# A change to a kernel

A Trainium2 kernel in raw Bass. Each change is traced through the code before it is run; then its result is given, and at the end why.

## The inputs

From the reference program:

~~~python
D_MODEL = 1024
BATCH = 1
SEQ = 256
DEPTH = 2
MEM_LEN = 256
BLK = 128
ROPE_THETA = 10000.0
EPS = 1e-6
NEG_INF = -1e30
A_HEADS = 8
A_KV_HEADS = 2
A_HEAD_DIM = 64
A_WINDOW = 128
B_HEADS = 8
B_Q_RANK = 256
B_KV_RANK = 128
B_NOPE = 64
B_ROPE = 32
B_V = 64
M_HEADS = 4
M_HEAD_DIM = 128
D_FF = 3584
N_EXPERTS = 8
TOP_K = 2
N_BRANCHES = 3
BRANCH_WIDTH = 512
IN_SIZES = (A_HEADS * A_HEAD_DIM,
            A_KV_HEADS * A_HEAD_DIM,
            A_KV_HEADS * A_HEAD_DIM,
            B_Q_RANK,
            B_KV_RANK,
            B_ROPE,
            M_HEADS * M_HEAD_DIM,
            N_BRANCHES * D_MODEL)
IN_WIDTH = 512 + 128 + 128 + 256 + 128 + 32 + 512 + 3 * 1024
kernel_name = "hybrid_gated_swa_mla_mem_moe_encoder"
_drawn_inputs = setup_inputs
def setup_inputs(seed: int = 0) -> dict:
    key = jax.random.key(seed)
    ks = jax.random.split(key, 24)
    n_dense = (DEPTH + 1) // 2
    n_moe = DEPTH // 2
    def w(k, shape, fan_in):
        return jax.random.normal(k, shape, jnp.float32) * (fan_in ** -0.5)
    def gain(k, shape):
        return 1.0 + 0.02 * jax.random.normal(k, shape, jnp.float32)
    x = jax.random.normal(ks[0], (BATCH, SEQ, D_MODEL), jnp.float32)
    mem = jax.random.normal(ks[1], (BATCH, MEM_LEN, D_MODEL), jnp.float32)
    positions = (jax.random.randint(ks[2], (BATCH, 1), 0, SEQ, dtype=jnp.int32)
                 + jnp.arange(SEQ, dtype=jnp.int32)[None, :])
    return {
        "x": x,
        "mem": mem,
        "positions": positions,
        "g_mix": gain(ks[3], (DEPTH, D_MODEL)),
        "w_in": w(ks[4], (DEPTH, D_MODEL, IN_WIDTH), D_MODEL),
        "g_q_lat": gain(ks[5], (DEPTH, B_Q_RANK)),
        "w_uq": w(ks[6], (DEPTH, B_Q_RANK, B_HEADS * (B_NOPE + B_ROPE)), B_Q_RANK),
        "g_kv_lat": gain(ks[7], (DEPTH, B_KV_RANK)),
        "w_ukv": w(ks[8], (DEPTH, B_KV_RANK, B_HEADS * (B_NOPE + B_V)), B_KV_RANK),
        "sink": 0.5 * jax.random.normal(ks[9], (DEPTH, A_HEADS), jnp.float32),
        "w_mem_kv": w(ks[10], (DEPTH, D_MODEL, 2 * M_HEADS * M_HEAD_DIM), D_MODEL),
        "w_branch": w(ks[11], (DEPTH, N_BRANCHES, BRANCH_WIDTH, D_MODEL), BRANCH_WIDTH),
        "w_out": w(ks[12], (DEPTH, D_MODEL, D_MODEL), D_MODEL),
        "g_ffn": gain(ks[13], (DEPTH, D_MODEL)),
        "w_gate_dense": w(ks[14], (n_dense, D_MODEL, D_FF), D_MODEL),
        "w_up_dense": w(ks[15], (n_dense, D_MODEL, D_FF), D_MODEL),
        "w_down_dense": w(ks[16], (n_dense, D_FF, D_MODEL), D_FF),
        "w_router": w(ks[17], (n_moe, D_MODEL, N_EXPERTS), D_MODEL),
        "w_gate_exp": w(ks[18], (n_moe, N_EXPERTS, D_MODEL, D_FF), D_MODEL),
        "w_up_exp": w(ks[19], (n_moe, N_EXPERTS, D_MODEL, D_FF), D_MODEL),
        "w_down_exp": w(ks[20], (n_moe, N_EXPERTS, D_FF, D_MODEL), D_FF),
        "g_mem": gain(ks[21], (D_MODEL,)),
        "g_final": gain(ks[22], (D_MODEL,)),
    }
def setup_inputs(seed=0):
    import zlib
    import numpy as np
    out = dict(_drawn_inputs(seed))
    spreads = {}
    factors = {'g_mix': 8.0,
     'g_q_lat': 8.0,
     'g_kv_lat': 3.746,
     'sink': 8.0,
     'g_mem': 8.0,
     'g_final': 7.991,
     'g_ffn': 3.373}
    for name, (base, spread) in spreads.items():
        noise = np.random.default_rng([zlib.crc32(name.encode()), seed]).standard_normal(out[name].shape)
        drawn = base * np.exp(spread * noise) if base else spread * noise
        out[name] = __import__('jax').numpy.asarray(drawn.astype(out[name].dtype))
    for name, factor in factors.items():
        out[name] = (out[name] * factor).astype(out[name].dtype)
    return out
~~~

## The kernel

This version passes the check below. Parts that the changes do not touch are left out, as marked.

~~~python
import math
from contextlib import ExitStack
import concourse.bass as bass
from concourse import mybir
F32 = mybir.dt.float32
F32R = mybir.dt.float32r
I32 = mybir.dt.int32
U32 = mybir.dt.uint32
ALU = mybir.AluOpType
ACT = mybir.ActivationFunctionType
AX = mybir.AxisListType
P = 128
TOK = 256
NT = TOK // P
D = 1024
KD = D // P
# ... lines 17 to 22 left out
D_FF = 3584
FF_GROUP = 512
GROUPS = D_FF // FF_GROUP
EXPERTS = 8
SLOTS = 128
# ... lines 28 to 38 left out
DEEP = 21
# ... lines 40 to 45 stand in the diff
assert PAIR_CHUNKS % RAW == 0 and PAIR_CHUNKS % SPLIT == 0
# ... lines 47 to 51 left out
class Tally:
    def __init__(self):
        self.count = {}
        self.events = {}
        self.body = None
    def add(self, name, key, n=1):
        self.count[name] = self.count.get(name, 0) + n
        self.events[name, key] = [self.count[name], 0, 1]
        if self.body is not None:
            self.body.append((name, key))
# ... lines 62 to 65 left out
        for name, key in self.body:
# ... lines 67 to 70 left out
    def after(self, name, key, it=0):
        base, per, _ = self.events[name, key]
        return base + it * per
    def last(self, name, key):
        base, per, times = self.events[name, key]
        return base + (times - 1) * per
    def before(self, name, key, it=0):
# ... lines 78 to 80 left out
def mixer_chunks(l):
    return ([("qa", l, c) for c in range(4)] + [("kvcq", l, c) for c in range(4)]
            + [("ckvkr", l, c) for c in range(2)] + [("qm", l, c) for c in range(4)]
            + [("uq", l, c) for c in range(2)] + [("ukv", l, 0)]
# ... lines 85 to 95 stand in the diff
    return [(tag, "D", g, c) for c in range(4)]
def build_tally():
    tl = Tally()
    areas, full_by, free_by, prior, latest = {}, {}, {}, {}, {}
    def psum(key, area, full=None, free=None):
        areas[key] = area
        if full is None:
            full = (f"psum_full{area}", key)
            tl.add(*full)
        if free is None:
            free = (f"psum_free{area}", key)
            tl.add(*free)
        full_by[key], free_by[key] = full, free
        prior[key], latest[area] = latest.get(area), key
    def split(key, area, full=None):
        psum(key, area, full)
        tl.add("hi_copied", key)
    tiles, experts_from = {}, [0]
    def chunks(keys):
        for key in keys:
# ... lines 116 to 139 left out
    for l in range(DEPTH):
# ... lines 141 to 163 left out
        for step in attention_steps():
# ... lines 165 to 213 left out
        else:
# ... lines 215 to 221 left out
            for half in range(2):
                areas["gather", half] = 3
                tl.add("hi_copied", ("gathered", "first", half))
                tl.add("psum_free3", ("gathered", "first", half))
# ... lines 226 to 259 stand in the diff
    return [("A", j) for j in range(4)] + [("B", j) for j in range(4)] + [("M", j) for j in range(2)]
def y_place(u):
    kind, j = attention_units()[u]
    return {"A": (j, 1), "B": (4 + j, 1), "M": (8 + 2 * j, 2)}[kind]
def attention_steps():
    gates = [(g, c) for g in range(6) for c in range(4)]
    n = len(attention_units())
    steps = []
    for u in range(n + 2):
        step = []
# ... lines 270 to 282 left out
def trunk_kernel(nc, A, inv_freq, out):
    tl, areas, full_by, free_by, prior, tiles = build_tally()
    units = attention_units()
    with ExitStack() as ctx:
        def sem(name):
            return ctx.enter_context(nc.semaphore(name))
        def sb_in(scope):
            def tensor(name, shape, dt=F32):
                line = 128 if math.prod(shape[1:]) >= 128 else 16
                return scope.enter_context(nc.sbuf_tensor(name, shape, dt, align_bytes=line))
            return tensor
        sb = sb_in(ctx)
# ... lines 295 to 303 left out
        ident = sb("ident", [P, P])
# ... lines 305 to 315 left out
        power = sb("power", [P, 4])
# ... lines 317 to 329 left out
        sb = sb_in(trunk)
# ... lines 331 to 333 left out
        normed = gates[:, 0:8, :].rearrange("p (t a) n -> p t (a n)", t=NT)
# ... lines 335 to 337 left out
        sb = sb_in(mixer)
# ... lines 339 to 341 left out
        sb = sb_in(attn)
# ... lines 343 to 354 left out
        sb = sb_in(rows)
# ... lines 356 to 360 left out
        sb = sb_in(attn)
# ... lines 362 to 369 left out
        sb = sb_in(mixing)
# ... lines 371 to 376 left out
        sb = sb_in(ffn)
# ... lines 378 to 385 left out
        mem_spill = [nc.dram_tensor(f"mem_spill{i}", (P, KD * TOK), F32, kind="Internal").ap() for i in range(2)]
        mixer.close()
        trunk.close()
        moe = ExitStack()
# ... lines 390 to 396 stand in the diff
        raw += [kM[:, l, :, :].rearrange("p h n -> p (h n)") for l in range(DEPTH)]
        raw += [vM[:, l, :, :].rearrange("p t n -> p (t n)") for l in range(DEPTH)]
        raw += in_gates + in_rows
# ... lines 400 to 412 stand in the diff
        logitsT = sb("logitsT", [EXPERTS, TOK])
        logits = sb("logits", [P, NT, EXPERTS])
# ... lines 415 to 420 left out
        hot = sb("hot", [P, 2, NT, EXPERTS])
# ... lines 422 to 429 stand in the diff
        slot_w = sb("slot_w", [P, 1])
        moe.close()
        ps = [ctx.enter_context(nc.psum_tensor(f"ps{a}", [P, CHUNK], F32)) for a in range(4)]
# ... lines 433 to 437 left out
        psum_full = [sem(f"psum_full{a}") for a in range(4)]
        psum_free = [sem(f"psum_free{a}") for a in range(4)]
        hi_copied = sem("hi_copied")
# ... lines 441 to 449 left out
        routing_constants = sem("routing_constants")
# ... lines 451 to 453 left out
        norm_done = sem("norm_done")
# ... lines 455 to 472 left out
        x_added = sem("x_added")
        silu_done = sem("silu_done")
        act_ready = sem("act_ready")
# ... lines 476 to 486 left out
        turns_ready = sem("turns_ready")
# ... lines 488 to 493 stand in the diff
                    "turns_ready": turns_ready, "x_added": x_added, "hT_split": hT_split}
        for a in range(4):
            counters[f"psum_full{a}"], counters[f"psum_free{a}"] = psum_full[a], psum_free[a]
        def wait_full(eng, key, it=0):
            name, event = full_by[key]
            eng.wait_ge(counters[name], tl.after(name, event, it))
# ... lines 500 to 503 left out
        def wait_free_in_loop(eng, key, it):
            a = areas[key]
            eng.wait_ge(psum_free[a], tl.before(f"psum_free{a}", key, it))
        def wait_read(eng, key, it=0):
            name, event = free_by[key]
            eng.wait_ge(counters[name], tl.after(name, event, it))
        def gathered_by(turn, half, name="psum_full3"):
            per_turn = tl.events[name, ("gathered", "next", half)][1]
            return turn * per_turn + tl.after(name, ("gathered", "first", half))
        def area(key):
            return ps[areas[key]]
        def chunk_no(key, it=0):
            return tl.before("chunk", key, it)
# ... lines 517 to 531 left out
        def chunk_source(key, it=0):
# ... lines 533 to 544 left out
            if kind == "uq":
                _, l, c = key
# ... lines 547 to 549 left out
            if kind == "gate":
                _, l, g, c = key
                n0 = COL_GATES + 512 * g
                return w_in[l, :, 2 * c:2 * c + 2, n0:n0 + 512]
            if kind == "branch":
                _, l, h, i, c = key
                return w_branch[l, i, :, 2 * c:2 * c + 2, 512 * h:512 * h + 512]
            if kind == "out":
                _, l, n, c = key
                return w_out[l, :, 2 * c:2 * c + 2, 512 * n:512 * n + 512]
            _, which, g, c = key
# ... lines 561 to 568 stand in the diff
                if which == "D":
# ... lines 570 to 574 left out
        def chunk_view(key, tile):
            kind = key[0]
            if kind == "ckvkr":
# ... lines 578 to 584 stand in the diff
            return {"ckvkr": 4 * (KV_RANK + B_ROPE), "uq": B_HEADS * B_QK}.get(key[0], CHUNK)
        opening = mem_chunks("memk", 0) + mem_chunks("memv", 0)
        late_k, late_v = mem_chunks("memk", 1), mem_chunks("memv", 1)
# ... lines 588 to 594 stand in the diff
        @block.sync
        def _(sp):
            def load(key, it=0, weights_of=None):
# ... lines 598 to 600 left out
                src = chunk_source(key, it if weights_of is None else weights_of)
                sp.dma_start(chunk_view(key, raw[tile(key)]), src).then_inc(chunk_loaded[tile(key)], 16)
            for t in range(NT):
                sp.dma_start(normed[:, t, :], A["mem"][0, P * t:P * (t + 1)]).then_inc(mem_loaded[t], 16)
# ... lines 605 to 650 left out
        def _(pool):
# ... lines 652 to 676 left out
            nc.gpsimd.affine_select(out=mask[:, 0, P:], in_=mask[:, 0, P:], compare_op=ALU.is_ge, fill=MASKED,
                                    base=0, pattern=[[-1, P]], channel_multiplier=1).then_inc(constants, 1)
            nc.gpsimd.affine_select(out=mask[:, 1, 0:P], in_=mask[:, 1, 0:P], compare_op=ALU.is_ge, fill=MASKED,
                                    base=0, pattern=[[1, P]], channel_multiplier=-1).then_inc(constants, 1)
            load_gain(1, A["g_mix"][0])
            for l in range(DEPTH):
                rstd_of(2 * l + 1)
                load_gain(2 * l + 2, A["g_ffn"][l])
                pool.wait_ge(chunk_used, tl.after("chunk", ("qa", l, 3)))
# ... lines 686 to 693 left out
                    nc.gpsimd.memset(zeros[:, :].bitcast(F32), 0.0).then_inc(zeros_ready, 1)
                else:
# ... lines 696 to 701 stand in the diff
                                   allow_small_or_imprecise_dtypes=True).then_inc(routing_constants, 1)
# ... lines 703 to 708 stand in the diff
            s = nc.scalar
            def hi_of(key, it=0):
                n = slot(key)
                w = chunk_width(key)
                loads, loads_per_turn, _ = tl.events[f"loaded{tile(key)}", key]
                eng.wait_ge(chunk_loaded[tile(key)], 16 * loads + it * (16 * loads_per_turn))
                if not isinstance(it, int) or n >= SPLIT:
                    eng.wait_ge(chunk_used, chunk_no(key, it) - SPLIT + 1)
                s.activation(whi[n % SPLIT][:, 0:w], raw[tile(key)][:, 0:w], ACT.Copy).then_inc(chunk_hi, 1)
            def copy_hi(key, dst, src, it=0):
                wait_full(eng, key, it)
                s.activation(dst, src, ACT.Copy).then_inc(hi_copied, 1)
# ... lines 721 to 922 left out
            s.activation(normed_hi[:, :, :], normed, ACT.Copy).then_inc(normed_hi_ready, 1)
            copy_out(("router",), logitsT[:, :], ps[2][0:EXPERTS, 0:TOK])
            eng.wait_ge(diff_ready, 1)
            s.activation(pair_e[:, :], pair_d[:, :], ACT.Exp).then_inc(ratio_ready, 1)
            eng.wait_ge(turns_ready, 1)
            turns = s.value_load(turns_i[0:1, 0:1], min_val=EXPERTS, max_val=2 * EXPERTS)
            def gathered_hi(turn):
                for half in range(2):
                    eng.wait_ge(psum_full[3], gathered_by(turn, half))
                    s.activation(xg_hi[:, 4 * half:4 * (half + 1), :].rearrange("p k n -> p (k n)"),
                                 ps[3][:, 512 * half:512 * (half + 1)], ACT.Copy).then_inc(hi_copied, 1)
            def turn_starts(turn):
                for key in moe_loop[0:AHEAD]:
                    hi_of(key, turn)
            s.activation(silu_m[:, 0:1], meansq[:, 0:1], ACT.Silu)
            turn_starts(0)
            gathered_hi(0)
            with s.Fori(0, turns) as e:
                done_m = [AHEAD]
                def upto(n):
                    for key in moe_loop[done_m[0]:n]:
# ... lines 944 to 972 stand in the diff
                cols = slice(512 * half, 512 * (half + 1))
                s.activation(y_out_hi[:, cols], ps[2][:, cols], ACT.Copy, scale=slot_w[:, 0:1]).then_inc(y_copied, 1)
            for t in range(NT):
                eng.wait_ge(x_added, tl.after("x_added", ("scatter", t), turns))
# ... lines 977 to 979 left out
        def _(eng):
            v = nc.vector
            steps = [0]
            def step(ins):
                steps[0] += 1
                ins.then_inc(dve_step, 1)
                eng.wait_ge(dve_step, steps[0])
# ... lines 987 to 992 left out
            def rest(key, lo, src, hi, it=0):
                eng.wait_ge(hi_copied, tl.after("hi_copied", key, it))
                v.tensor_tensor(lo, src, hi.bitcast(F32), ALU.subtract).then_inc(psum_free[areas[key]], 1)
# ... lines 996 to 1079 left out
            for l in range(DEPTH):
# ... lines 1081 to 1256 left out
                if l == 0:
# ... lines 1258 to 1291 left out
                    def add_down(t, half):
                        wait_full(eng, ("down", t, half))
                        cols = slice(512 * half, 512 * (half + 1))
                        v.tensor_tensor(x[:, t, cols], ps[2 + t][:, cols], x[:, t, cols], ALU.add).then_inc(x_added, 1)
# ... lines 1296 to 1301 left out
                        add_down(1, half)
# ... lines 1303 to 1309 stand in the diff
            step(v.max(top8[:, 1, :], logits[:, 1, :]))
# ... lines 1311 to 1318 left out
            v.tensor_tensor(routed[:, :, :], hot[:, 0, :, :], hot[:, 1, :, :], ALU.add).then_inc(masks_ready, 1)
# ... lines 1320 to 1330 left out
            step(v.tensor_tensor(both, both, routed[:, :, :].rearrange("p t e -> p (t e)"), ALU.mult))
            for turn in range(2):
# ... lines 1333 to 1339 stand in the diff
                ins = v.tensor_scalar(onehot_next[:, t, :], iotaS[:, :], cur_next[:, t:t + 1], None, ALU.is_equal)
            ins.then_inc(routed_sem, 1)
            step(v.tensor_scalar(turns_f[:, :], most[:, :], SLOTS + 0.5, float(EXPERTS), ALU.is_gt, ALU.mult))
            step(v.tensor_scalar(turns_f[:, :], turns_f[:, :], float(EXPERTS), None, ALU.add))
            v.tensor_copy(turns_i[:, :], turns_f[:, :]).then_inc(turns_ready, 1)
            for t in range(NT):
                v.tensor_copy(back[:, P * t:P * (t + 1)], ones[:, :])
            eng.wait_ge(turns_ready, 1)
            turns = v.value_load(turns_i[0:1, 0:1], min_val=EXPERTS, max_val=2 * EXPERTS)
            def slots_of(e):
                v.tensor_copy(cur_next[:, :], route[:, bass.ds(e, 1), :].rearrange("p a b -> p (a b)")).then_inc(picked, 1)
                eng.wait_ge(picked, e)
                for t in range(NT):
                    ins = v.tensor_scalar(onehot_next[:, t, :], iotaS[:, :], cur_next[:, t:t + 1], None, ALU.is_equal)
                ins.then_inc(routed_sem, 1)
            def gathered_lo(turn):
                for half in range(2):
                    part = slice(4 * half, 4 * (half + 1))
                    eng.wait_ge(hi_copied, gathered_by(turn, half, "hi_copied"))
                    v.tensor_tensor(xg_lo[:, part, :].rearrange("p k n -> p (k n)"), ps[3][:, 512 * half:512 * (half + 1)],
                                    xg_hi[:, part, :].rearrange("p k n -> p (k n)").bitcast(F32),
                                    ALU.subtract).then_inc(psum_free[3], 1)
            def y_rest(cols):
                v.scalar_tensor_tensor(y_out_lo[:, cols], ps[2][:, cols], slot_w[:, 0:1], y_out_hi[:, cols].bitcast(F32),
                                       ALU.mult, ALU.subtract).then_inc(y_split, 1)
            def add_scattered(e):
                for t in range(NT):
                    key = ("scatter", t)
                    wait_full(eng, key, e)
                    v.tensor_tensor(x[:, t, :], area(key)[:, :], x[:, t, :], ALU.add).then_inc(x_added, 1)
# ... lines 1370 to 1377 stand in the diff
                    for key in moe_loop[done_m[0]:n]:
                        lo_of(key, e)
                    done_m[0] = max(done_m[0], n)
                def moe_product(g):
# ... lines 1382 to 1411 stand in the diff
                y_rest(slice(512 * half, 512 * (half + 1)))
            add_scattered(turns)
            norm(5, x, x)
        @block.tensor
        def _(pe):
            mm = nc.tensor.matmul
            def three(o, w_hi, w_lo, a_hi, a_lo, start, stop, stationary):
                for i, (w, a) in enumerate(((w_hi, a_hi), (w_hi, a_lo), (w_lo, a_hi))):
                    lhsT, rhs = (w, a) if stationary else (a, w)
                    ins = mm(o, lhsT, rhs, start=start and i == 0, stop=stop and i == 2, skip_group_check=True)
                return ins
            def wait_chunk(key, it=0):
                pe.wait_ge(chunk_split, chunk_no(key, it) + 1)
                n = slot(key) % SPLIT
                return whi[n], wlo[n]
# ... lines 1427 to 1434 left out
            def moving_chunk(key, a_hi, a_lo, outs, blocks, width, first, last, it=0):
                hi, lo = wait_chunk(key, it)
                for kk in range(blocks):
                    w = slice(width * kk, width * (kk + 1))
                    for t, o in enumerate(outs):
                        ins = three(o, hi[:, w], lo[:, w], a_hi(kk, t), a_lo(kk, t),
                                    first and kk == 0, last and kk == blocks - 1, False)
                return ins
            def used(ins):
                ins.then_inc(chunk_used, 1)
# ... lines 1445 to 1741 left out
            def gather():
                for k in range(KD):
                    for t in range(NT):
                        for i, part in enumerate((normed_hi, normed_lo)):
                            ins = mm(ps[3][:, SLOTS * k:SLOTS * (k + 1)], part[:, t, P * k:P * (k + 1)],
                                     onehot_next[:, t, :], start=t == 0 and i == 0, stop=t == NT - 1 and i == 1)
                    if k % (KD // 2) == KD // 2 - 1:
                        ins.then_inc(psum_full[3], 1)
            def scatter(e, in_halves=False):
                pe.wait_ge(y_split, e + 1)
                for t in range(NT):
                    for half in range(2):
                        if in_halves and t == 0 and half == 1:
                            pe.wait_ge(y_split, e + 2)
                        w = slice(512 * half, 512 * (half + 1))
                        for i, part in enumerate((y_out_hi, y_out_lo)):
                            ins = mm(area(("scatter", t))[:, w], back[:, P * t:P * (t + 1)], part[:, w], start=i == 0, stop=i == 1)
                    ins.then_inc(psum_full[areas["scatter", t]], 1)
            keep_busy(8)
# ... lines 1761 to 1766 stand in the diff
            with nc.tensor.Fori(0, turns) as e:
                pe.wait_ge(psum_free[3], gathered_by(e, 0, "psum_free3"))
                def transposed_act(g):
# ... lines 1770 to 1817 stand in the diff
          "w_up_exp", "w_down_exp", "g_mem", "g_final"]
# ... lines 1819 to 1837 left out
~~~

## The check

Each version is built for the chip and then run in the instruction-level simulator with its race detector on. The run must end, and the outputs must be finite and agree with the reference within bounds. A version can fail by a data race, a semaphore race, a deadlock, NaN or inf, wrong values, a read of memory that it has not written, or a refusal by the build. The simulator fills memory that was never written with NaN and refuses most reads of bytes that still belong to an earlier tile.

## Change 1, to the kernel above

~~~diff
--- before.py
+++ after.py
@@ -40,6 +40,8 @@
 LATE = 3
 SPLIT = 4
 AHEAD = 2
+WIDE = 3
+ROWS_SPLIT = 4
 FFN_CHUNKS = 3 * GROUPS * 4
 PAIR_CHUNKS = 24
 assert FFN_CHUNKS % DEEP == 0 and FFN_CHUNKS % SPLIT == 0
@@ -85,11 +87,6 @@
             + [("gate", l, g, c) for g in range(6) for c in range(4)]
             + [("branch", l, h, i, c) for h in range(2) for i in range(BRANCHES) for c in range(2)]
             + [("out", l, n, c) for part in range(2) for n in range(2) for c in (2 * part, 2 * part + 1)])
-def group_order():
-    steps = [("GU", 0)]
-    for g in range(1, GROUPS):
-        steps += [("GU", g), ("D", g - 1)]
-    return steps + [("D", GROUPS - 1)]
 def group_chunks(tag, kind, g):
     if kind == "GU":
         return [(tag, "G", g, c) for c in range(4)] + [(tag, "U", g, c) for c in range(4)]
@@ -226,34 +223,39 @@
             experts_from[0] = tl.count["chunk"]
             tl.enter_loop()
             tl.add("routed", "onehot_next")
-            for kind, g in group_order():
-                last_chunk = chunks(group_chunks("moe", kind, g))
-                if kind == "GU":
-                    tl.add("silu_done", ("moe", g))
-                    tl.add("act_ready", ("moe", g))
-                    psum(("moe", "GU", g), 0, last_chunk, ("act_ready", ("moe", g)))
-                    if g == 0:
-                        for t in range(NT):
-                            tl.add("x_added", ("scatter", t))
-                            psum(("scatter", t), (3, 2)[t], free=("x_added", ("scatter", t)))
-                        split(("moe", "T", 0), 1)
-                elif g + 1 < GROUPS:
-                    split(("moe", "T", g + 1), 1)
-            for half in range(2):
-                tl.add("psum_full3", ("gathered", "next", half))
-                tl.add("hi_copied", ("gathered", "next", half))
-                tl.add("psum_free3", ("gathered", "next", half))
+            for which, s in expert_order():
+                last_chunk = chunks(expert_chunks(which, s))
+                if which == "G":
+                    tl.add("silu_done", ("moe", s))
+                    psum(("moe", "G", s), 0, last_chunk, ("silu_done", ("moe", s)))
+                elif which == "U":
+                    tl.add("act_ready", ("moe", s))
+                    psum(("moe", "U", s), 1, last_chunk, ("act_ready", ("moe", s)))
+                if (which, s) == ("G", 0):
+                    for t in range(NT):
+                        tl.add("x_added", ("scatter", t))
+                        psum(("scatter", t), (3, 2)[t], free=("x_added", ("scatter", t)))
+                if (which, s) == ("U", WIDE):
+                    for half in range(2):
+                        tl.add("psum_full3", ("gathered", "next", half))
+                        tl.add("hi_copied", ("gathered", "next", half))
+                        tl.add("psum_free3", ("gathered", "next", half))
+                done = {("G", 1): 0, ("D", 0): 1, ("D", 1): 2, ("D", 2): 3}
+                if (which, s) in done:
+                    split(("moe", "T", done[which, s]), 3)
             tl.leave_loop(EXPERTS)
     return tl, areas, full_by, free_by, prior, tiles
 def dense_pair():
     return [("pair", "GU", 1), ("pair", "D", 0), ("pair", "GU", 2), ("pair", "D", 1)]
-def before_silu(g):
-    return order_index("GU", g) + 8 + SPLIT - 1
-def before_split(g):
-    return order_index("GU", 0) + 8 + SPLIT if g == 0 else order_index("D", g - 1) + 4 + SPLIT - 1
-def order_index(kind, g):
-    steps = group_order()
-    return sum(8 if k == "GU" else 4 for k, _ in steps[:steps.index((kind, g))])
+def expert_order():
+    return [("G", 0), ("U", 0), ("G", 1), ("U", 1), ("D", 0), ("G", 2), ("U", 2), ("D", 1),
+            ("G", 3), ("U", 3), ("D", 2), ("D", 3)]
+def expert_chunks(which, s):
+    return [("moe", which, s, c) for c in range(8 if s < WIDE else 4)]
+def through(which, s, c=None):
+    steps = expert_order()
+    n = sum(len(expert_chunks(*step)) for step in steps[:steps.index((which, s))])
+    return n + (len(expert_chunks(which, s)) if c is None else c + 1) + SPLIT - 1
 def gate_order():
     return [2 * i + h for h in range(2) for i in range(BRANCHES)]
 def attention_units():
@@ -390,7 +392,8 @@
         sb = sb_in(moe)
         in_rows = [sb(f"raw{i}", [P, CHUNK]) for i in range(DEEP - LATE, DEEP)]
         y_out_hi = sb("y_out_hi", [P, D], F32R)
-        normed_lo = sb("normed_lo", [P, NT, D], F32R)
+        held = sb("held", [P, NT, D])
+        x_rows = held[:, 0, :]
         normed_hi = sb("normed_hi", [P, NT, D], F32R)
         in_gates = [sb(f"raw{i}", [P, CHUNK]) for i in range(DEEP - LATE - 2, DEEP - LATE)]
         raw += [sb(f"raw{i}", [P, CHUNK]) for i in range(RAW, RAW + 6)]
@@ -400,13 +403,18 @@
         assert len(raw) == DEEP
         xg_hi = sb("xg_hi", [P, KD, SLOTS], F32R)
         xg_lo = sb("xg_lo", [P, KD, SLOTS], F32R)
-        actm_hi = [sb(f"actm_hi{i}", [P, 4, SLOTS], F32R) for i in range(2)]
-        actm_lo = [sb(f"actm_lo{i}", [P, 4, SLOTS], F32R) for i in range(2)]
+        gathering = ExitStack()
+        normed_lo = sb_in(gathering)("normed_lo", [P, NT, D], F32R)
+        gathering.close()
+        actm_hi = [sb(f"actm_hi{i}", [P, j, SLOTS], F32R) for i, j in enumerate((8, 4))]
+        actm_lo = [sb(f"actm_lo{i}", [P, j, SLOTS], F32R) for i, j in enumerate((8, 4))]
+        normed_rows = nc.dram_tensor("normed_rows", (TOK, D), F32, kind="Internal").ap()
         y_out_lo = sb("y_out_lo", [P, D], F32R)
         back = sb("back", [P, TOK], F32R)
+        back_next = sb("back_next", [P, TOK], F32R)
         onehot_next = sb("onehot_next", [P, NT, SLOTS], F32R)
-        silu_m = sb("silu_m", [P, FF_GROUP])
-        act_m = sb("act_m", [P, FF_GROUP])
+        silu_m = sb("silu_m", [P, 2 * FF_GROUP])
+        act_m = sb("act_m", [P, 2 * FF_GROUP])
         earlier = sb("earlier", [P, P])
         ones = sb("ones", [P, P])
         iotaS = sb("iotaS", [P, SLOTS])
@@ -422,8 +430,12 @@
         routed = sb("routed", [P, NT, EXPERTS])
         route_w = sb("route_w", [P, NT, EXPERTS])
         iota8 = sb("iota8", [P, EXPERTS])
-        route = sb("route", [P, 2 * EXPERTS + 1, 4])
-        cur_next = sb("cur_next", [P, 4])
+        route = sb("route", [P, 2 * EXPERTS + 1, 8])
+        cur_next = sb("cur_next", [P, 8])
+        token = sb("token", [P, NT])
+        row_index = sb("row_index", [P, 1], U32)
+        pool_scratch = sb("pool_scratch", [P, 1])
+        slot_w_next = sb("slot_w_next", [P, 1])
         most = sb("most", [P, 1])
         turns_f = sb("turns_f", [P, 1])
         turns_i = sb("turns_i", [P, 1], I32)
@@ -488,6 +500,10 @@
         picked = sem("picked")
         routed_sem = sem("routed")
         back_full = sem("back_full")
+        back_copied = sem("back_copied")
+        row_index_ready = sem("row_index_ready")
+        rows_stored = sem("rows_stored")
+        rows_in = sem("rows_in")
         stored = sem("stored")
         counters = {"chunk": chunk_used, "qa_ready": qa_ready, "k_ready": k_ready, "qb_copied": qb_copied,
                     "exp_done": exp_done, "silu_done": silu_done, "act_ready": act_ready,
@@ -561,8 +577,10 @@
             if kind == "moe":
                 w = expert_w[which][it]
                 if which == "D":
-                    return w[4 * g + c]
-                return w[:, 2 * c:2 * c + 2, FF_GROUP * g:FF_GROUP * (g + 1)]
+                    return w[8 * g + c]
+                if g < WIDE:
+                    return w[:, c, 2 * FF_GROUP * g:2 * FF_GROUP * (g + 1)]
+                return w[:, 2 * c:2 * c + 2, 2 * FF_GROUP * g:]
             w = dense_w[which][0]
             if kind == "dense":
                 g = GROUPS - 1 if g == "last" else g
@@ -578,7 +596,7 @@
                 return tile[:, 0:4 * (KV_RANK + B_ROPE)].rearrange("p (k n) -> p k n", k=4)
             if kind == "uq":
                 return tile[:, 0:B_HEADS * B_QK]
-            if kind == "ukv" or key[1] == "D":
+            if kind == "ukv" or key[1] == "D" or kind == "moe" and key[2] < WIDE:
                 return tile[:, :]
             return tile[:, :].rearrange("p (k n) -> p k n", k=2)
         def chunk_width(key):
@@ -588,7 +606,7 @@
         dense_first = group_chunks("dense", "GU", 0)
         dense_loop = [c for tag, kind, g in dense_pair() for c in group_chunks(tag, kind, g)]
         dense_last = group_chunks("dense", "D", "last")
-        moe_loop = [c for kind, g in group_order() for c in group_chunks("moe", kind, g)]
+        moe_loop = [c for which, s in expert_order() for c in expert_chunks(which, s)]
         DENSE_TURNS = (GROUPS - 1) // 2
         assert len(dense_loop) == PAIR_CHUNKS and len(moe_loop) == FFN_CHUNKS
         block = ctx.enter_context(nc.Block())
@@ -696,6 +714,8 @@
                     nc.gpsimd.memset(ones[:, :], 1.0).then_inc(routing_constants, 1)
                     nc.gpsimd.memset(slot_w[:, :], 0.0).then_inc(routing_constants, 1)
                     nc.gpsimd.memset(route[:, 2 * EXPERTS, :], -1.0).then_inc(routing_constants, 1)
+                    nc.gpsimd.iota(token[:, :], pattern=[[P, NT]], base=0, channel_multiplier=1,
+                                   allow_small_or_imprecise_dtypes=True).then_inc(routing_constants, 1)
                     nc.gpsimd.iota(iota8[:, :], pattern=[[1, EXPERTS]], base=0, channel_multiplier=0,
                                    allow_small_or_imprecise_dtypes=True).then_inc(routing_constants, 1)
                     nc.gpsimd.iota(iotaS[:, :], pattern=[[1, SLOTS]], base=0, channel_multiplier=0,
@@ -703,6 +723,16 @@
                     pool.wait_ge(routing_constants, 1)
                     nc.gpsimd.affine_select(out=earlier[:, :], in_=ones[:, :], compare_op=ALU.is_gt, fill=0.0, base=0,
                                             pattern=[[1, P]], channel_multiplier=-1).then_inc(routing_constants, 1)
+            pool.wait_ge(norm_done, NT * 5)
+            pool.dma_start(normed_rows.rearrange("(t p) d -> p t d", p=P), held[:, :, :]).then_inc(rows_stored, 16)
+            pool.wait_ge(rows_stored, 16)
+            pool.wait_ge(turns_ready, 1)
+            turns = nc.gpsimd.value_load(turns_i[0:1, 0:1], min_val=EXPERTS, max_val=2 * EXPERTS)
+            with nc.gpsimd.Fori(0, turns) as e:
+                pool.wait_ge(row_index_ready, e + 1)
+                nc.gpsimd.tensor_copy(pool_scratch[:, :], slot_w[:, :])
+                nc.gpsimd.indirect_dma_start(x_rows, None, normed_rows,
+                                             bass.IndirectOffsetOnAxis(ap=row_index[:, 0:1], axis=0)).then_inc(rows_in, 16)
             rstd_of(5)
         @block.scalar
         def _(eng):
@@ -944,29 +974,38 @@
                         hi_of(key, e)
                     done_m[0] = max(done_m[0], n)
                 def moe_silu(g):
-                    wait_full(eng, ("moe", "GU", g), e)
+                    wait_full(eng, ("moe", "G", g), e)
                     if g:
                         eng.wait_ge(act_ready, tl.after("act_ready", ("moe", g - 1), e))
-                    s.activation(silu_m[:, :], ps[0][:, 0:FF_GROUP], ACT.Silu).then_inc(silu_done, 1)
+                    n = len(expert_chunks("D", g)) * P
+                    s.activation(silu_m[:, 0:n], ps[0][:, 0:n], ACT.Silu).then_inc(silu_done, 1)
                 def moe_hi(g):
                     key = ("moe", "T", g)
                     wait_full(eng, key, e)
-                    s.activation(actm_hi[g % 2][:, :, :], ps[1][:, 0:FF_GROUP].rearrange("p (a n) -> p a n", a=4),
+                    j = len(expert_chunks("D", g))
+                    s.activation(actm_hi[g // WIDE][:, :, :], ps[3][:, 0:P * j].rearrange("p (a n) -> p a n", a=j),
                                  ACT.Copy).then_inc(hi_copied, 1)
                 upto(4)
                 eng.wait_ge(chunk_used, chunk_no(moe_loop[0], e))
                 s.activation(y_out_hi[:, :], ps[2][:, :], ACT.Copy, scale=slot_w[:, 0:1]).then_inc(y_copied, 1)
-                upto(before_silu(0))
+                upto(through("G", 0))
                 moe_silu(0)
-                upto(before_split(0))
+                upto(through("G", 1))
+                moe_silu(1)
                 moe_hi(0)
-                for g in range(1, GROUPS):
-                    upto(before_silu(g))
-                    moe_silu(g)
-                    upto(before_split(g))
-                    moe_hi(g)
+                upto(through("D", 0))
+                moe_hi(1)
+                upto(through("G", 2))
+                moe_silu(2)
+                upto(through("D", 1))
+                moe_hi(2)
+                upto(through("G", 3))
+                moe_silu(3)
+                upto(through("U", 3))
+                gathered_hi(e + 1)
+                upto(through("D", 2, ROWS_SPLIT))
+                moe_hi(3)
                 upto(FFN_CHUNKS)
-                gathered_hi(e + 1)
                 turn_starts(e + 1)
             eng.wait_ge(chunk_used, chunk_no(moe_loop[0], turns))
             for half in range(2):
@@ -1303,7 +1342,7 @@
             eng.wait_ge(normed_hi_ready, 1)
             v.tensor_tensor(normed_lo[:, :, :], normed, normed_hi[:, :, :].bitcast(F32), ALU.subtract).then_inc(normed_split, 1)
             wait_full(eng, ("router_T",))
-            eng.wait_ge(routing_constants, 6)
+            eng.wait_ge(routing_constants, 7)
             v.tensor_copy(logits[:, :, :], ps[2][:, 0:NT * EXPERTS].rearrange("p (t n) -> p t n", t=NT)).then_inc(psum_free[2], 1)
             wait_read(eng, ("router_T",))
             v.max(top8[:, 0, :], logits[:, 0, :])
@@ -1333,7 +1372,8 @@
                 part = route[:, EXPERTS * turn:EXPERTS * (turn + 1), :]
                 v.tensor_scalar(part[:, :, 0:NT], logits[:, :, :].rearrange("p t e -> p e t"), float(1 + SLOTS * turn),
                                 None, ALU.subtract)
-                step(v.tensor_copy(part[:, :, 2:2 + NT], route_w[:, :, :].rearrange("p t e -> p e t")))
+                v.tensor_copy(part[:, :, 3:3 + 2 * NT:2], token[:, :].unsqueeze(1).to_broadcast([P, EXPERTS, NT]))
+                step(v.tensor_copy(part[:, :, 2:2 + 2 * NT:2], route_w[:, :, :].rearrange("p t e -> p e t")))
             step(v.tensor_reduce(most[:, :], ps[3][:, NT * EXPERTS:(NT + 1) * EXPERTS], AX.X, ALU.max))
             step(v.tensor_copy(cur_next[:, :], route[:, 0, :]))
             for t in range(NT):
@@ -1370,8 +1410,13 @@
             def turn_starts(turn):
                 for key in moe_loop[0:AHEAD]:
                     lo_of(key, turn)
+            def slots_out(src):
+                v.tensor_copy(slot_w_next[:, :], src[:, TOK:TOK + 1])
+                v.tensor_copy(back_next[:, :], src[:, 0:TOK]).then_inc(back_copied, 1)
             turn_starts(0)
             gathered_lo(0)
+            eng.wait_ge(back_full, 1)
+            slots_out(ps[1])
             with v.Fori(0, turns) as e:
                 done_m = [AHEAD]
                 def upto(n):
@@ -1382,30 +1427,42 @@
                     eng.wait_ge(silu_done, tl.after("silu_done", ("moe", g), e))
                     if g:
                         wait_full(eng, ("moe", "T", g - 1), e)
-                    v.tensor_tensor(act_m[:, :], ps[0][:, FF_GROUP:], silu_m[:, :], ALU.mult).then_inc(act_ready, 1)
+                    wait_full(eng, ("moe", "U", g), e)
+                    n = len(expert_chunks("D", g)) * P
+                    v.tensor_tensor(act_m[:, 0:n], ps[1][:, 0:n], silu_m[:, 0:n], ALU.mult).then_inc(act_ready, 1)
                 def moe_rest(g):
-                    rest(("moe", "T", g), actm_lo[g % 2][:, :, :],
-                         ps[1][:, 0:FF_GROUP].rearrange("p (a n) -> p a n", a=4), actm_hi[g % 2][:, :, :], e)
+                    j = len(expert_chunks("D", g))
+                    rest(("moe", "T", g), actm_lo[g // WIDE][:, :, :],
+                         ps[3][:, 0:P * j].rearrange("p (a n) -> p a n", a=j), actm_hi[g // WIDE][:, :, :], e)
                 upto(4)
                 eng.wait_ge(y_copied, e + 1)
                 y_rest(slice(0, D))
-                upto(before_silu(0))
+                slots_of(e + 1)
+                upto(through("G", 0))
+                add_scattered(e)
+                v.tensor_copy(slot_w[:, :], slot_w_next[:, :])
+                v.tensor_copy(back[:, :], back_next[:, :].bitcast(F32))
+                upto(through("U", 0))
                 moe_product(0)
-                upto(before_split(0))
+                eng.wait_ge(back_full, e + 2)
+                v.tensor_copy(row_index[:, :], ps[3][:, TOK + 1:TOK + 2]).then_inc(row_index_ready, 1)
+                slots_out(ps[3])
+                upto(through("G", 1))
                 moe_rest(0)
-                add_scattered(e)
-                eng.wait_ge(back_full, e + 1)
-                v.tensor_copy(slot_w[:, :], ps[1][:, FF_GROUP + TOK:FF_GROUP + TOK + 1])
-                v.tensor_copy(back[:, :], ps[1][:, FF_GROUP:FF_GROUP + TOK])
-                upto(before_split(0) + 4)
-                slots_of(e + 1)
-                for g in range(1, GROUPS):
-                    upto(before_silu(g))
-                    moe_product(g)
-                    upto(before_split(g))
-                    moe_rest(g)
+                upto(through("U", 1))
+                moe_product(1)
+                upto(through("D", 0))
+                moe_rest(1)
+                upto(through("U", 2))
+                moe_product(2)
+                upto(through("D", 1))
+                moe_rest(2)
+                upto(through("U", 3))
+                moe_product(3)
+                gathered_lo(e + 1)
+                upto(through("D", 2, ROWS_SPLIT))
+                moe_rest(3)
                 upto(FFN_CHUNKS)
-                gathered_lo(e + 1)
                 turn_starts(e + 1)
             for half in range(2):
                 eng.wait_ge(y_copied, turns + (half + 1))
@@ -1761,6 +1818,14 @@
             pe.wait_ge(normed_split, 1)
             pe.wait_ge(routed_sem, 1)
             gather()
+            def slots_back(dst):
+                slots = onehot_next[:, :, :].bitcast(F32)
+                for t in range(NT):
+                    mm(dst[:, TOK:TOK + 2], slots[:, t, :], cur_next[:, 2 + 2 * t:4 + 2 * t], start=t == 0, stop=t == NT - 1)
+                for t in range(NT):
+                    ins = nc.tensor.transpose(dst[:, P * t:P * (t + 1)], slots[:, t, :], ident[:, :])
+                ins.then_inc(back_full, 1)
+            slots_back(ps[1])
             keep_busy(4)
             pe.wait_ge(turns_ready, 1)
             turns = nc.tensor.value_load(turns_i[0:1, 0:1], min_val=EXPERTS, max_val=2 * EXPERTS)
@@ -1770,48 +1835,64 @@
                     key = ("moe", "T", g)
                     pe.wait_ge(act_ready, tl.after("act_ready", ("moe", g), e))
                     wait_free_in_loop(pe, key, e)
-                    for j in range(4):
-                        ins = nc.tensor.transpose(ps[1][:, P * j:P * (j + 1)], act_m[:, P * j:P * (j + 1)], ident[:, :])
-                    ins.then_inc(psum_full[1], 1)
-                for kind, g in group_order():
-                    if kind == "GU":
-                        if g:
-                            pe.wait_ge(act_ready, tl.after("act_ready", ("moe", g - 1), e))
-                        for which in "GU":
-                            o = ps[0][:, 0:FF_GROUP] if which == "G" else ps[0][:, FF_GROUP:]
-                            for c in range(4):
-                                if which == "G" and g == 0 and c == 2:
-                                    pe.wait_ge(psum_free[3], gathered_by(e, 1, "psum_free3"))
-                                ins = moving_chunk(("moe", which, g, c), lambda kk, t: xg_hi[:, 2 * c + kk, :],
-                                                   lambda kk, t: xg_lo[:, 2 * c + kk, :], [o], 2, 512, c == 0, c == 3, e)
-                                used(ins)
-                        if g == 0:
-                            scatter(e)
-                            slots = onehot_next[:, :, :].bitcast(F32)
-                            for t in range(NT):
-                                mm(ps[1][:, FF_GROUP + TOK:FF_GROUP + TOK + 1], slots[:, t, :], cur_next[:, 2 + t:3 + t],
-                                   start=t == 0, stop=t == NT - 1)
-                            for t in range(NT):
-                                ins = nc.tensor.transpose(ps[1][:, FF_GROUP + P * t:FF_GROUP + P * (t + 1)], slots[:, t, :],
-                                                          ident[:, :])
-                            ins.then_inc(back_full, 1)
-                            transposed_act(0)
-                    else:
+                    for j in range(len(expert_chunks("D", g))):
+                        ins = nc.tensor.transpose(ps[3][:, P * j:P * (j + 1)], act_m[:, P * j:P * (j + 1)], ident[:, :])
+                    ins.then_inc(psum_full[3], 1)
+                def transposed_rows():
+                    pe.wait_ge(rows_in, e * 16 + 16)
+                    pe.wait_ge(psum_free[3], tl.after("psum_free3", ("moe", "T", 2), e))
+                    for k in range(KD):
+                        ins = nc.tensor.transpose(ps[3][:, SLOTS * k:SLOTS * (k + 1)], x_rows[:, P * k:P * (k + 1)], ident[:, :])
+                        if k % (KD // 2) == KD // 2 - 1:
+                            ins.then_inc(psum_full[3], 1)
+                def up_chunk(which, g, c):
+                    key, acc = ("moe", which, g, c), ps["GU".index(which)]
+                    if g == WIDE:
+                        return moving_chunk(key, lambda kk, t: xg_hi[:, 2 * c + kk, :], lambda kk, t: xg_lo[:, 2 * c + kk, :],
+                                            [acc[:, 0:FF_GROUP]], 2, 512, c == 0, c == 3, e)
+                    hi, lo = wait_chunk(key, e)
+                    for half in range(2):
+                        w = slice(512 * half, 512 * (half + 1))
+                        ins = three(acc[:, w], hi[:, w], lo[:, w], xg_hi[:, c, :], xg_lo[:, c, :], c == 0, c == KD - 1, False)
+                    return ins
+                def down_chunk(g, c):
+                    hi, lo = wait_chunk(("moe", "D", g, c), e)
+                    for half in range(2):
+                        w = slice(512 * half, 512 * (half + 1))
+                        ins = three(ps[2][:, w], hi[:, w], lo[:, w], actm_hi[g // WIDE][:, c, :], actm_lo[g // WIDE][:, c, :],
+                                    g == 0 and c == 0, g == WIDE and c == 3, False)
+                    return ins
+                for which, g in expert_order():
+                    if (which, g) == ("U", 0):
+                        pe.wait_ge(back_copied, e + 1)
+                    if (which, g) == ("G", 1):
+                        pe.wait_ge(silu_done, tl.after("silu_done", ("moe", 0), e))
+                    if which == "D":
                         wait_read(pe, ("moe", "T", g), e)
                         if g == 0:
                             pe.wait_ge(x_added, tl.after("x_added", ("scatter", 1), e))
-                        for j in range(4):
-                            hi, lo = wait_chunk(("moe", "D", g, j), e)
-                            for half in range(2):
-                                w = slice(512 * half, 512 * (half + 1))
-                                ins = three(ps[2][:, w], hi[:, w], lo[:, w], actm_hi[g % 2][:, j, :],
-                                            actm_lo[g % 2][:, j, :], g == 0 and j == 0, g == GROUPS - 1 and j == 3, False)
-                            used(ins)
-                        if g + 1 < GROUPS:
-                            transposed_act(g + 1)
-                        if g + 2 == GROUPS:
-                            pe.wait_ge(routed_sem, tl.after("routed", "onehot_next", e))
-                            gather()
+                    for c in range(len(expert_chunks(which, g))):
+                        if which == "D":
+                            used(down_chunk(g, c))
+                            if g == 2 and c == ROWS_SPLIT:
+                                transposed_act(3)
+                        else:
+                            if (which, g) == ("G", 0) and c == KD // 2:
+                                pe.wait_ge(psum_free[3], gathered_by(e, 1, "psum_free3"))
+                            used(up_chunk(which, g, c))
+                    if (which, g) == ("G", 0):
+                        scatter(e)
+                    if (which, g) == ("U", 0):
+                        pe.wait_ge(x_added, tl.after("x_added", ("scatter", 0), e))
+                        pe.wait_ge(routed_sem, tl.after("routed", "onehot_next", e))
+                        slots_back(ps[3])
+                    if (which, g) == ("G", 1):
+                        pe.wait_ge(back_copied, e + 2)
+                        transposed_act(0)
+                    if which == "D" and g < 2:
+                        transposed_act(g + 1)
+                    if (which, g) == ("U", WIDE):
+                        transposed_rows()
             scatter(turns, in_halves=True)
 INPUTS = ["x", "mem", "positions", "g_mix", "w_in", "g_q_lat", "w_uq", "g_kv_lat", "w_ukv", "sink", "w_mem_kv",
           "w_branch", "w_out", "g_ffn", "w_gate_dense", "w_up_dense", "w_down_dense", "w_router", "w_gate_exp",
~~~

### Trace

1. Hunks in order.
   - Constants `WIDE`, `ROWS_SPLIT`.
   - `group_order` removed.
   - Tally loop rebuilt: G in area 0, U in area 1, all T events and the gathered events in area 3.
   - `expert_order`, `expert_chunks`, `through` replace the old index helpers.
   - SBUF: `held` takes the place of `normed_lo`, which moves over the later tiles; `actm_*` resized; `back_next`, wider `silu_m`/`act_m`, `route` and `cur_next` eight wide; `token`, `row_index`, `pool_scratch`, `slot_w_next`, DRAM `normed_rows`.
   - Semaphores `back_copied`, `row_index_ready`, `rows_stored`, `rows_in`.
   - Chunk source and view for 1024-wide G/U chunks; `moe_loop` rebuilt.
   - Pool: `token` iota, row store, a gather loop.
   - Scalar, Vector and Tensor expert loops rebuilt; `routing_constants` wait 6 to 7; route columns; `slots_back`, `transposed_rows`.

2. Chunk counts. G, U and D each give 8+8+8+4 = 28, in all 84 = `FFN_CHUNKS`. G chunk g=2 reads columns 2048:3072 and g=3 reads 3072:3584 in two k blocks. D reads `w[8 * g + c]`, last index 27. The view `key[2] < WIDE` matches the whole 1024-column tile. This agrees.

3. Does `through` block ACT on a chunk that PE cannot reach? `through("G", 0)` = 8+3 = 11, so the last chunk split is 10, which needs chunks 0..6 used. PE can use 0..7 without silu. For `through("D", 2, 4)` the position is just after the fifth D2 chunk plus 3, and its last wait needs uses only up to the fourth D2 chunk. PE reaches those before `transposed_act(3)`. No cycle comes from this helper.

4. Route columns: `0:NT` holds slots, `3:7:2` gives tokens in 3 and 5, `2:6:2` gives weights in 2 and 4. `cur_next[:, 2 + 2 * t:4 + 2 * t]` picks (weight, token). Columns 6 and 7 of rows 0..15 have no printed writer, yet `v.tensor_copy(cur_next[:, :], route[:, 0, :])` moves all eight. Nothing later uses columns 6 and 7, so no output depends on them. Whether the copy itself is refused is not settled by the printed lines; the suspicion stays open.

5. Who writes `held` before `pool.dma_start(normed_rows..., held[:, :, :])`? No printed line writes it under that name. The layout (old `normed_lo` produced from `normed`, with `in_gates` following) suggests that it lies over `normed`, whose bytes the norm wrote, and the wait `norm_done` fits that reading. The allocation lines that would prove this are left out. It remains a second open suspicion.

6. Slot hand-over. Before the loop `slots_back(ps[1])` raises `back_full` to 1 and `slots_out(ps[1])` raises `back_copied` to 1. In turn 0, PE waits `back_copied` ≥ 1 before U0, writes `ps[3]` after `x_added` of scatter 0, and `back_full` reaches 2. Vector waits `e + 2` = 2, copies `row_index`, then raises `back_copied` to 2, which PE awaits before T0. Turn e=3 uses 4, 5, 5 in the same way. The target of `keep_busy(4)` is in left-out lines.

7. Row gather. Pool waits `row_index_ready` ≥ e+1 and the DMA adds 16; PE waits `rows_in` ≥ 16e+16. `x_rows` is overwritten only after the next `row_index`, which follows the later turn's U0 work. PE's `transposed_rows` of turn e precedes that in its queue, and the Trainium skill's PSUM page says that matmuls complete in program order. The full 16 means all data has landed, as the DMA page states. This closes.

8. The area 3 counters now. Let E be a counter's value on entering the loop. Before the loop, for each half, `tl.add("hi_copied", ("gathered", "first", half))` and the `psum_free3` twin are the last additions, so the first events stand at E-1 and E.
   Loop additions to `hi_copied`: T0, T1, T2 (after G1, D0, D1), gathered half 0 and half 1 at U3, then T3 after D2. That is six per turn: T0..T2 = E+1..E+3, halves = E+4 and E+5, T3 = E+6.

9. Does `gathered_by` still name the gathered events? It is unchanged: `return turn * per_turn + tl.after(name, ("gathered", "first", half))`. For turn 1 on `hi_copied` it gives E-1+6 = E+5 and E+6. Under the old tally the halves were the last two of nine additions (seven T, then two), E+8 and E+9, and the formula gave E-1+9 and E+9, which agreed. Now it gives the second half for the first, and T3 for the second.

10. Run turn 0 at that place. Vector reaches `gathered_lo(e + 1)` and for half 0 waits `hi_copied` ≥ E+5. For half 1 it waits E+6, the count of T3's copy, issued by `moe_hi(3)`.
   `moe_hi(3)` waits for PE's T3 transposes. `transposed_act(3)` first does `wait_free_in_loop(pe, key, e)` on `psum_free3`, the value before T3, namely both gathered halves freed: E+5 there. Only Vector's two `gathered_lo` subtractions supply E+4 and E+5. Vector can perform half 1 only after T3's copy, so PE waits for Vector, Vector for ACT, ACT for PE.

11. Could ACT run ahead and break the ring? Its program places `gathered_hi(e + 1)` before `moe_hi(3)`. With the `psum_full3` events in the same relation (their first additions lie in left-out lines, but the old code needed the same E-1 and E), per turn is 7: scatter 1, T 3, halves E+5 and E+6, T3 E+7. ACT waits E+6, then E+7, so it stops at half 1 itself. Even with ACT passing there, step 10 holds on printed lines alone.

12. Any other source of increments? `hi_copied` gets one per `copy_hi`, `moe_hi` and `gathered_hi` half; no spare one exists in the turn. `turn_starts` raises `chunk_hi`. Nothing else frees area 3. The first turn cannot finish whatever the scheduling. The pre-loop `gathered_by(0, half)` gives exactly E-1 and E, so execution does reach this point.

13. Weighing. The ring of step 10 is certain on every schedule, in turn 0, from printed lines. The unwritten route columns and the unwritten name `held` come earlier in the run, but whether they are refused is not shown. The forecast is a hang of Vector, Scalar and Tensor at the gathered rows before T3.

Verdict before the run: it deadlocks (chance of passing: 4 in 100).

### Result

The version read memory that it had not written, or went out of bounds.

~~~text
RuntimeError: Attempt to read data for sbuf tensor held (id: 90) accessed memory that's potentially conflicting with
  - gates (line 294, 
~~~

## Trying a fix

The message, which is cut, refuses a read of `held` (id 90) because its bytes may conflict with `gates`, allocated at line 294 of a helper. Step 5 left this open. The first `held` read is Pool's row store; `normed` is a view of `gates`, and no printed line writes `held` before that store. `held` likely lies over those bytes, but its name owns none of them yet. The store must read `normed`; the later gather may write `x_rows`. Two printed faults remain. Steps 8 to 11: T3 now follows the gathered halves, so the first halves plus a turn's total overshoot by one; Scalar and Vector need the "next" events. Step 4: route columns 6 and 7 are copied unwritten, so Pool's fill, awaited by Vector, should cover all rows.

~~~diff
--- before.py
+++ after.py
@@ -525,6 +525,8 @@
             eng.wait_ge(counters[name], tl.after(name, event, it))
         def gathered_by(turn, half, name="psum_full3"):
-            per_turn = tl.events[name, ("gathered", "next", half)][1]
-            return turn * per_turn + tl.after(name, ("gathered", "first", half))
+            base, per_turn, _ = tl.events[name, ("gathered", "next", half)]
+            if isinstance(turn, int) or name == "psum_free3":
+                return turn * per_turn + tl.after(name, ("gathered", "first", half))
+            return turn * per_turn + (base - per_turn)
         def area(key):
             return ps[areas[key]]
@@ -714,5 +716,5 @@
                     nc.gpsimd.memset(ones[:, :], 1.0).then_inc(routing_constants, 1)
                     nc.gpsimd.memset(slot_w[:, :], 0.0).then_inc(routing_constants, 1)
-                    nc.gpsimd.memset(route[:, 2 * EXPERTS, :], -1.0).then_inc(routing_constants, 1)
+                    nc.gpsimd.memset(route[:, :, :], -1.0).then_inc(routing_constants, 1)
                     nc.gpsimd.iota(token[:, :], pattern=[[P, NT]], base=0, channel_multiplier=1,
                                    allow_small_or_imprecise_dtypes=True).then_inc(routing_constants, 1)
@@ -725,5 +727,5 @@
                                             pattern=[[1, P]], channel_multiplier=-1).then_inc(routing_constants, 1)
             pool.wait_ge(norm_done, NT * 5)
-            pool.dma_start(normed_rows.rearrange("(t p) d -> p t d", p=P), held[:, :, :]).then_inc(rows_stored, 16)
+            pool.dma_start(normed_rows.rearrange("(t p) d -> p t d", p=P), normed).then_inc(rows_stored, 16)
             pool.wait_ge(rows_stored, 16)
             pool.wait_ge(turns_ready, 1)
~~~

The store now reads the bytes under the name that wrote them, and `x_rows` is read only after a DMA wrote it as `held`. With E as in step 8, turn 0 waits E+4 and E+5 on `hi_copied`, so T3 can follow. PE's `psum_free3` waits keep the old formula: exact in turn 0, and already met later because D3 waits for T3's read. Left-out uses of `ps[1]` by `keep_busy`, and the indirect gather, which no run has reached, remain the risks. Chance of passing: 66 in 100.

The patched version failed with a data race.

~~~text
RaceCondition: Single-core race (core 0)
WRITE(slot_w) without proper synchronization with prior op READ(slot_w) which is Pool instruction #50, but this WRITE is only synchronized with Pool instructions through #48.
Prior Instruction I-1784 :  PL TensorCopy wait:S[row_index_ready]>=R[Pool_tmp_1781] out=[dt.float32@pool_scratch_set:[[1, 128], [1, 1]]] in=[dt.float32@slot_w_set:[[1, 128], [1, 1]]] 
Current Instruction I-4627 : DVE TensorCopy out=[dt.float32@slot_w_set:[[1, 128], [1, 1]]] in=[dt.float32@slot_w_next_set:[[1, 128], [1, 1]]] 
~~~

### A second try, on top of the first

The run shows that the first refusal is gone; a race that it hid now shows. Vector I-4627, `v.tensor_copy(slot_w[:, :], slot_w_next[:, :])`, writes `slot_w` while Pool instruction #50, I-1784, which copies `slot_w` into `pool_scratch`, may still read it; Vector is ordered only through Pool's #48. Change 1 added both. The copy raises no semaphore, and `rows_in` reports only the gather DMA behind it. So the chain `rows_in`, Tensor, Vector covers `row_index` but not this read. Nothing consumes `pool_scratch`, so the copied value is free: reading `ones`, which no printed line writes after its fill, removes the shared operand. The next turn's copy also overwrites `pool_scratch` unordered by any semaphore; an increment and a wait after the DMA order that too.

~~~diff
--- before.py
+++ after.py
@@ -502,4 +502,5 @@
         back_full = sem("back_full")
         back_copied = sem("back_copied")
+        scratch_copied = sem("scratch_copied")
         row_index_ready = sem("row_index_ready")
         rows_stored = sem("rows_stored")
@@ -733,7 +734,8 @@
             with nc.gpsimd.Fori(0, turns) as e:
                 pool.wait_ge(row_index_ready, e + 1)
-                nc.gpsimd.tensor_copy(pool_scratch[:, :], slot_w[:, :])
+                nc.gpsimd.tensor_copy(pool_scratch[:, :], ones[:, 0:1]).then_inc(scratch_copied, 1)
                 nc.gpsimd.indirect_dma_start(x_rows, None, normed_rows,
                                              bass.IndirectOffsetOnAxis(ap=row_index[:, 0:1], axis=0)).then_inc(rows_in, 16)
+                pool.wait_ge(scratch_copied, e + 1)
             rstd_of(5)
         @block.scalar
~~~

Pool's copy no longer touches `slot_w`, so the named conflict cannot recur. `ones` is filled before `routing_constants` reaches the 7 that Vector awaits, and Pool reads it after `row_index_ready`. The new semaphore rises once a turn and Pool awaits e + 1, which its own copy supplies, so no ring arises. The run has not completed, so a later race or the `keep_busy` use of `ps[1]` may still show. Chance of passing: 72 in 100.

The patched version passed the check.

The run confirms that the refusal, the race and any hang are gone; the patched version was not run on a chip. Reading `ones` cures the reported race and gives up only a value that nothing consumed. The `scratch_copied` wait orders the next turn's overwrite of `pool_scratch`. That wait, the `gathered_by` edit and the `route` fill were not tested alone.

## Why change 1 failed

The first rule is in the check's text: the simulator "refuses most reads of bytes that still belong to an earlier tile". Before the change this place held `normed_lo`, which Vector wrote under that name before Tensor read it.

A second fault lay behind it. By the Trainium skill's GPSIMD page, a Pool instruction's completion holds back only what waits on its semaphore; here the gather DMA's count did not cover the copy issued before it, as the report shows. Before the change no printed Pool line read `slot_w` in the expert loop, so Vector's rewrite needed no such wait.

For a chip the first fault is unclear. If `held` lies exactly over `normed`, which has the same 2048 elements per partition, the stored bytes would be right and only the checker would object to this store. At any other offset wrong rows would be gathered. The allocation lines that fix this are not printed. Nor are the lines in which the norm writes `normed`; the patch rests on them, and the run that passed bears it out.

The trace in hindsight. Step 5 found the place, then excused it: the layout "suggests that it lies over `normed`". Overlap does not help, because the check goes by the tensor that owns the bytes. Step 13 said that refusal "is not shown", though the check's text states it. Step 12's "so execution does reach this point" is false: the run stopped at the store.

So the verdict of step 13, a deadlock, was not what this run met. The hang of steps 8 to 12 recounts correctly. The patched version takes the in-loop counts there, so it lacks this fault; the hang itself was never run. Step 4's open point is removed by the fill of all `route` rows, which was not run alone.

Step 7's "This closes" passed over Pool's `tensor_copy` from `slot_w`, which Vector rewrites. The second run reported exactly that race.

To carry over. When a change reads a newly allocated tensor that reuses closed memory, look for a write under that very name before the first read. Most reads of bytes that still belong to an older tensor are refused by this checker, so an overlap with no such write is a finding rather than an excuse. Then list every operand that each new instruction reads, and ask what orders the next writer, above all one on another engine, after that read.
